# Hybrid layer: gated retention and banded attention, seven-product projections, final norm

A Trainium2 kernel in Tile, and a series of changes to it. Each change is traced through the code, then its result is given.

The kernel normalises a 1024 by 2048 input, projects it through `w_in` with seven block products per unit (`PRODUCTS`) after the first unit, runs retention and banded attention as background jobs, and projects the gated result through `w_out`. Each fp32 operand of the projections is split into a high part by Activation and a remainder by DVE, and `mm3` accumulates three matmuls per pair in PSUM. Background work is written as generators: `advance()` adds one to `clock` and `tick()` resumes every job once, in list order, between groups of matmuls. Until clock 33 `all_manual` holds PE, SP, Pool, Activation and DVE to program order; after that PE, SP and Pool stay ordered and single instructions are pinned through `behind`. Each `comb` tag (`c1` to `c7`) has one slot; those of `c4` to `c7` first hold raw input rows and later the split operands, so a new tile's first write waits for the last access to the old one.

## The inputs

The reference program's inputs, by name, type and shape:

~~~text
x: float32 [1, 1024, 2048]
w_in: float32 [1, 2048, 6656]
w_out: float32 [1, 2048, 2048]
norm_w: float32 [1, 2048]
decay_fwd: float32 [1, 8]
decay_bwd: float32 [1, 8]
gn_w: float32 [1, 1024]
gn_b: float32 [1, 1024]
sink: float32 [1, 8]
final_norm_w: float32 [2048]
~~~

## The kernel

This version passes the check below. Parts that the changes do not touch are left out, as marked.

~~~python
from collections import deque
from contextlib import ExitStack
import concourse.bass as bass
import concourse.tile as tile
from concourse import mybir
from concourse.masks import make_identity
from concourse._compat import with_exitstack
F32 = mybir.dt.float32
F32R = mybir.dt.float32r
BF16 = mybir.dt.bfloat16
AF = mybir.ActivationFunctionType
ALU = mybir.AluOpType
AX = mybir.AxisListType
PSUM = bass.MemoryType.PSUM
DRAM = bass.MemoryType.DRAM
P = 128
S = 1024
D = 2048
KT = D // P
NT = S // P
HALF = 512
RH = 8
AH = 8
KVH = 2
GN_EPS = 1e-5
NORM_EPS = 1e-6
SCALE = float(P) ** -0.5
M = 4
PRODUCTS = (1, 2, 6, 5, 7, 3, 4)
ON_X = (1, 6, 7, 4)
BLOCKS = {
# ... lines 32 to 34 left out
T_RQ, T_RK, T_RV, T_RG, T_AQ, T_AK, T_AV, T_AG = 0, 8, 16, 24, 32, 40, 42, 44
EARLY = ("akv", "aq0", "aq1", "rk0", "rq0")
LATE = ("rv0", "rk1", "rq1", "rv1")
GATES = ("ag0", "ag1", "rg0", "rg1")
PHASES = ((0, EARLY), (1, EARLY + LATE), (0, LATE + GATES), (1, GATES))
AHEAD = 2
ORDERED = {getattr(mybir.EngineType, n) for n in ("PE", "SP", "Pool", "Activation", "DVE")}
@with_exitstack
def hybrid_layer_kernel(
    ctx: ExitStack,
    tc: tile.TileContext,
    x, w_in, w_out, norm_w, decay_fwd, decay_bwd, gn_w, gn_b, sink, final_norm_w,
    rot_r, rot_a, dist_f, dist_b, steps, band,
    out,
):
    nc = tc.nc
    x, w_in, w_out, out = x[0], w_in[0], w_out[0], out[0]
    const = ctx.enter_context(tc.tile_pool(name="const", bufs=1))
    dram = ctx.enter_context(tc.tile_pool(name="dram", bufs=1, space=DRAM))
    psp = ctx.enter_context(tc.tile_pool(name="psp", bufs=4, space=PSUM))
    def right(name):
        return tc.tile_pool(name=name, bufs=1, reuse_waits="tile", side="right")
    def pj():
        return psp.tile([P, HALF], F32, name="pj", tag="pj", bufs=4)
    def ax():
        return psp.tile([P, HALF], F32, name="ax", tag="ax", bufs=4)
    def low(dst, src, high):
        nc.vector.tensor_tensor(out=dst, in0=src, in1=high.bitcast(F32), op=ALU.subtract)
    def split(dst_h, dst_l, src):
        nc.scalar.copy(out=dst_h, in_=src)
        low(dst_l, src, dst_h)
    def add(dst, a, b):
        nc.vector.tensor_tensor(out=dst, in0=a, in1=b, op=ALU.add)
    def sub(dst, a, b):
        return nc.vector.tensor_tensor(out=dst, in0=a, in1=b, op=ALU.subtract)
    def mm3(po, aH, aL, bH, bL, first=True, last=True, **kw):
        nc.tensor.matmul(po, aH, bH, start=first, stop=False, **kw)
        nc.tensor.matmul(po, aH, bL, start=False, stop=False, **kw)
        nc.tensor.matmul(po, aL, bH, start=False, stop=last, **kw)
    def behind(it, ins):
        if it:
            tc.keep_in_program_order(ins)
    def blk(i, n=1):
        return slice(i * P, (i + n) * P)
    def half(i):
        return slice(i * HALF, (i + 1) * HALF)
    def chunks(t):
        return t.rearrange("p (c e) -> p c e", e=P)
    ctx.enter_context(tc.manual_schedule(engines={mybir.EngineType.PE, mybir.EngineType.SP, mybir.EngineType.Pool}))
    jobs = []
    def start(job):
        if next(job, True) is None:
            jobs.append(job)
    def tick():
        jobs[:] = [j for j in jobs if next(j, True) is None]
    def idle(n):
        for _ in range(n):
            yield
    def together(*parts):
        parts = list(parts)
        while parts:
            parts = [p for p in parts if next(p, True) is None]
            yield
    pr = [dram.tile([P, S], F32, name=f"pr{i}") for i in range(52)]
    mix = [dram.tile([P, S], F32, name=f"mix{i}") for i in range(KT)]
    kept = [{i: dram.tile([P, 2, M, HALF], F32R, name=f"kept{k}_{i}") for i in PRODUCTS} for k in range(2)]
    ident = const.tile([P, P], F32, name="ident")
    make_identity(nc, ident)
    vec_t = const.tile([P, KT + 2 * RH], F32, name="vec_t")
    nw, gw, gb = vec_t[:, 0:KT], vec_t[:, KT:KT + RH], vec_t[:, KT + RH:]
    rms = const.tile([P, NT], F32, name="rms")
    neg_half = const.tile([P, NT], F32, name="neg_half")
    nc.vector.memset(neg_half, -0.5)
    combp = ctx.enter_context(tc.tile_pool(name="comb", bufs=1))
    wp = ctx.enter_context(tc.tile_pool(name="wp", bufs=1))
    w_v = w_in.rearrange("(k p) c -> p k c", p=P)
    def comb_tile(i):
        return combp.tile([P, 2, M, HALF], F32R, name=f"c{i}", tag=f"c{i}")
    def ct():
        return wp.tile([P, HALF], F32, name="ct", tag="ct", bufs=8)
    def operand(src, k0=0, k1=M):
        wH, wL = (wp.tile([P, M, 2 * P], F32R, name=n, tag=n, bufs=AHEAD) for n in ("wH", "wL"))
        split(wH[:, k0:k1], wL[:, k0:k1], src[:, k0:k1])
        return wH, wL
    def quarter(part, b, n, k):
        t = wp.tile([P, M, 2 * P], F32, name=f"a{n}{k}", tag=f"a{n}{k}")
        k0, c0 = (2 * part + k - 1) * M, BLOCKS[b] + 2 * P * (n - 1)
        nc.sync.dma_start(out=t, in_=w_v[:, k0:k0 + M, c0:c0 + 2 * P])
        return t
    QUARTERS = ((1, 1), (1, 2), (2, 1), (2, 2))
    units = [(part, b) for part, blocks in PHASES for b in blocks]
    w_next = {}
    def operands():
        for u in range(len(units)):
            a = dict(w_next)
            if u == 0:
                for (n, k), last in zip(QUARTERS + QUARTERS[:2], (False, False, True, True, True, True)):
                    op = operand(a[n, k], 0, 2 if (n, k, last) == (1, 1, False) else M)
                    if last:
                        w_next[n, k] = quarter(*units[1], n, k)
                    yield op
                continue
            def then(n, k):
                if u + 1 < len(units):
                    w_next[n, k] = quarter(*units[u + 1], n, k)
                else:
                    place_free(n, k)
# ... lines 142 to 144 left out
            s2 = wp.tile([P, M, 2 * P], F32, name="s2", tag="s2")
            behind(clock[0] >= 33, sub(a11, a11, a21))
            sub(s2, a22, a11)
            yield op
# ... lines 149 to 166 left out
    def combine(b11, b12, b21, b22, tmp, sink):
        t = {1: b11, 2: b21, 7: b12, 3: b22}
        def sums():
            t1, t2 = tmp(), tmp()
            sub(t1, b12, b11)
            sub(t2, b22, t1)
            t.update({5: t1, 6: t2, 4: t2})
        def put(i):
            if i == 7:
                sub(b12, b22, b12)
            if i == 4:
                sub(t[4], b21, t[4])
            split(*sink(i), t[i])
        return sums, put
    done, seen = set(), set()
    comb = {}
    stores = []
    def flush():
        for first, dst, t in stores:
            if first:
                nc.sync.dma_start(out=dst, in_=t)
            else:
                nc.gpsimd.dma_start(out=dst, in_=t, accum_op=ALU.add)
        stores.clear()
    def evict(b, i, a, bank, held):
        def store(n, m, t):
            stores.append((b not in seen, pr[BLOCKS[b] // P + 2 * n + a][:, half(m)], t))
        if i in (1, 6, 5, 4):
            t = ct()
            nc.scalar.copy(out=t, in_=bank)
            if i == 4:
                store(1, 0, t)
            else:
                held[i, a] = t
        else:
            t = held.pop(({2: 1, 7: 5, 3: 6}[i], a))
            add(t, bank, t)
            store(*{2: (0, 0), 7: (1, 1), 3: (0, 1)}[i], t)
    ops, ready = operands(), deque()
    unscaled = []
    def prepare():
        if (op := next(ops, None)) is not None:
            ready.append(op)
    def first_block(b, of):
        ops_, t = {}, 0
        for m, order in ((0, QUARTERS), (1, QUARTERS[2:] + QUARTERS[:2])):
            for n, k in order:
                if k == 1:
                    banks = [pj(), pj()]
                if t not in (0, 3, 4):
                    prepare()
                if t not in (4, 5):
                    ops_[n, k] = ready.popleft()
                wH, wL = ops_[n, k]
                for q in range(M):
                    if q == M - 1:
                        flush()
                    for a in range(2):
                        cH, cL = of[k, m]
                        mm3(banks[a], wH[:, q, blk(a)], wL[:, q, blk(a)], cH[:, q], cL[:, q], k == 1 and q == 0, k == 2 and q == M - 1)
                        if k == 2 and q == M - 1:
                            e = ct()
                            nc.scalar.copy(out=e, in_=banks[a])
                            (unscaled if m == 0 else stores).append((True, pr[BLOCKS[b] // P + 2 * (n - 1) + a][:, half(m)], e))
                    advance()
# ... lines 232 to 234 left out
    def project(on_done, on_free):
        for p, (part, blocks) in enumerate(PHASES):
            for b in blocks:
# ... lines 238 to 240 left out
                X, Y = [pj(), pj()], [pj(), pj()]
                held = {}
                for i in PRODUCTS:
                    prepare()
                    wH, wL = ready.popleft()
                    bank, c = (X if i in ON_X else Y), comb[i]
                    for k in range(M):
# ... lines 248 to 263 left out
    PART = D // 2
    stp_ = ExitStack()
    st = stp_.enter_context(right("st"))
    src0 = st.tile([P, 2, M, S], F32, name="src", tag="src")
    xh = {}
    xs = {}
    for i, of in ((7, [(t, 0) for t in range(4)]), (5, [(t, 1) for t in range(4)]), (6, [(4, 0), (4, 1), (5, 0), (5, 1)]),
                  (4, [(6, 0), (6, 1), (7, 0), (7, 1)])):
        xs[i] = combp.tile([P, 4, PART], F32, name="xt", tag=f"c{i}")
        xh.update({of[j]: xs[i][:, j] for j in range(4)})
    junk = st.tile([P, 2, PART], BF16, name="junk", tag="tt", bufs=4)
    def load_xs(q, dst, t, n, c):
        q.dma_start(out=dst, in_=x[blk(t, n), c].rearrange("(t p) c -> p t c", p=P))
    def load_first(q, t, c):
        c = blk(2 * c, 2)
        load_xs(q, xs[7][:, t:t + 2, c], t, 2, c)
    ssx = st.tile([P, 3, NT], F32, name="ssx")
    def squares(t, i, act, q=None):
        c, to = slice(0, PART) if q is None else half(q), 2 if i == 1 else q or 0
        if act:
            nc.scalar.activation(out=junk[:, 0, c], in_=xh[t, i][:, c], func=AF.Square, accum_out=ssx[:, to, t:t + 1])
        else:
            nc.vector.tensor_tensor_reduce(out=junk[:, 1, c], in0=xh[t, i][:, c], in1=xh[t, i][:, c], scale=1.0, scalar=0.0,
                                           op0=ALU.mult, op1=ALU.add, accum_out=ssx[:, to, t:t + 1])
    def factors_of(a, b):
        rs, ss = rms[:, a:b], ssx[:, :, a:b]
        if a < 4:
            add(ss[:, 0], ss[:, 0], ss[:, 1])
        nc.vector.scalar_tensor_tensor(out=rs, in0=ss[:, 0], scalar=D * NORM_EPS, in1=ss[:, 2], op0=ALU.add, op1=ALU.add)
        nc.gpsimd.tensor_tensor(out=rs, in0=rs, in1=neg_half[:, a:b], op=ALU.pow)
    def scale_x(t):
        if t == NT - 1:
            nc.scalar.activation(out=xh[t, 0], in_=xh[t, 0], func=AF.Copy, scale=rms[:, t:t + 1])
        else:
            nc.vector.tensor_scalar(out=xh[t, 0], in0=xh[t, 0], scalar1=rms[:, t:t + 1], scalar2=None, op0=ALU.mult)
    def turn(dst, parts, k):
        pt = ax()
        for i, part in enumerate(parts):
            nc.tensor.transpose(pt[:, blk(i)], part, ident)
        nc.scalar.activation(out=dst, in_=pt, func=AF.Copy, scale=nw[:, k:k + 1])
    def turn_x(m, k):
        turn(src0[:, k // M, k % M, half(m)], [xh[4 * m + i, 0][:, blk(k)] for i in range(4)], k)
    def keep(part):
        for i in PRODUCTS:
            for hl in range(2):
                assert held_part[i] == part
                nc.sync.dma_start(out=kept[part][i][:, hl].bitcast(F32), in_=comb[i][:, hl].bitcast(F32))
                yield from idle(6 if part == 0 else 12)
        kept_parts.add(part)
    held_part, kept_parts = {}, set()
    parts = [[], []]
    def parts_of(part, src):
        parts[part] += [combine(*(src[:, s, 2 * j:2 * j + 2, half(m)] for s in range(2) for m in range(2)),
                                lambda: st.tile([P, 2, HALF], F32, name="tt", bufs=4),
                                lambda i, j=j: tuple(comb[i][:, hl, 2 * j:2 * j + 2] for hl in range(2))) for j in range(2)]
    def hold(i, part):
        comb[i] = comb_tile(i)
        held_part[i] = part
    def second_part():
        x2 = x[:, PART:].rearrange("s (h c) -> s h c", h=2)
        src = None
        for j in range(2):
            for m in range(2):
                xp = []
                for t in range(4 * m, 4 * m + 4):
                    xp.append(st.tile([P, 2, 2 * P], F32, name="xp", bufs=4))
                    nc.sync.dma_start(out=xp[-1], in_=x2[blk(t), :, 2 * P * j:2 * P * (j + 1)])
                yield from idle(10)
                for i in range(4):
                    nc.vector.tensor_scalar(out=xp[i], in0=xp[i], scalar1=rms[:, 4 * m + i:4 * m + i + 1], scalar2=None, op0=ALU.mult)
                yield from idle(3)
                if src is None:
                    src = st.tile([P, 2, M, S], F32, name="src", tag="src")
                for s in range(2):
                    for i in range(2):
                        turn(src[:, s, 2 * j + i, half(m)], [xp[t][:, s, blk(i)] for t in range(4)], (2 + s) * M + 2 * j + i)
                        yield
        parts_of(1, src)
        for sums, _ in parts[1]:
            yield from idle(4)
            sums()
    vec = st.tile([KT, P], F32, name="vec")
    all_manual = ExitStack()
    all_manual.enter_context(tc.manual_schedule(engines=ORDERED))
    a11 = w_next[1, 1] = wp.tile([P, M, 2 * P], F32, name="a11", tag="a11")
    def half_of_a11(k0):
        c0 = BLOCKS[units[0][1]]
        nc.sync.dma_start(out=a11[:, k0:k0 + 2], in_=w_v[:, k0:k0 + 2, c0:c0 + 2 * P])
# ... lines 352 to 360 left out
    def load_row(t):
        nc.sync.dma_start(out=xs[6 if t < 6 else 4][:, t % 2 * 2:t % 2 * 2 + 2].rearrange("p a b -> p (a b)"), in_=x[blk(t)])
# ... lines 363 to 368 left out
    def rotate(pool, table, sets):
        for m in range(2):
            cs = [pool.tile([P, HALF], F32, name=f"rt{k}") for k in range(2)]
            for k in range(2):
                nc.sync.dma_start(out=cs[k], in_=table[:, k, half(m)])
            for of in sets:
                ts = [pool.tile([P, HALF], F32, name=f"rx{k}") for k in range(2)]
# ... lines 376 to 382 left out
                for t, f in zip(ts, cs):
                    behind(True, nc.vector.tensor_tensor(out=t[u], in0=t[u], in1=f[u], op=ALU.mult))
                yield
                add(ts[0][u], ts[0][u], ts[1][u])
# ... lines 387 to 390 left out
    def rotate_att(pool, *sets):
        return rotate(pool, rot_a, [([(c, 0, 32) for c in tiles], [(c, r, 16) for c in tiles for r in (16, 0)]) for tiles in sets])
    def transposed(src):
        for b in range(2):
            pt = ax()
            for t in range(4):
                nc.tensor.transpose(pt[:, blk(t)], src[:, blk(b * 4 + t)], ident)
            yield b, pt
    clock = [0]
    since = {}
    finished = set()
    def needs(*blocks):
        while not all(b in done for b in blocks):
            yield
        while clock[0] < max(since[b] for b in blocks) + 8:
            yield
    def attention():
        with right("att") as att:
            bnd = att.tile([P, 3 * P], F32, name="bnd")
            nc.sync.dma_start(out=bnd, in_=band)
            snk = att.tile([P, AH], F32, name="snk")
            nc.sync.dma_start(out=snk, in_=sink.to_broadcast([P, AH]))
            kv = {}
            def fetch(n, c):
                kv[n] = att.tile([P, S], F32, name="ld", bufs=2)
                nc.sync.dma_start(out=kv[n], in_=pr[c])
            def take_k():
                kv["k"] = kH, kL = [att.tile([P, S], F32R, name="k" + c) for c in "HL"]
                split(kH, kL, kv["ldk"])
            def take_v():
                kv["v"] = vH, vL = [att.tile([P, NT, P], F32R, name="v" + c) for c in "HL"]
                for b, pt in transposed(kv["ldv"]):
                    split(vH[:, 4 * b:4 * b + 4], vL[:, 4 * b:4 * b + 4], chunks(pt))
                    yield
            def heads(i):
                q = att.tile([P, 2, S], F32, name="q")
                for h in range(2):
                    nc.sync.dma_start(out=q[:, h], in_=pr[T_AQ + i + h])
                (kH, kL), (vH, vL) = kv["k"], kv["v"]
                st = {}
                def window(n):
                    return max(n - 1, 0), min(n + 2, NT)
                def queries(n):
                    st["q", n] = qH, qL = [att.tile([P, 2, P], F32R, name="qb" + c, bufs=2) for c in "HL"]
                    split(qH, qL, q[:, :, blk(n)])
                def scores(n):
                    lo, hi = window(n)
                    w = (hi - lo) * P
                    moff = (lo - n + 1) * P
                    qH, qL = st.pop(("q", n))
                    for h in range(2):
                        sp = ax()
                        mm3(sp[:, 0:w], qH[:, h], qL[:, h], kH[:, lo * P:hi * P], kL[:, lo * P:hi * P])
                        st["s", n, h] = s = att.tile([P, 3 * P + 1], F32, name="s", bufs=4)
                        sink_h = snk[:, i + h:i + h + 1]
                        nm = att.tile([P, 1], F32, name="nm", bufs=4)
# ... lines 447 to 450 left out
                        den = att.tile([P, 1], F32, name="den", bufs=4)
# ... lines 452 to 454 left out
                def turn(n):
                    lo, hi = window(n)
                    st["p", n] = pH, pL = [att.tile([P, 3, 2, P], F32R, name="p" + c) for c in "HL"]
                    for h in range(2):
                        s, pt = st.pop(("s", n, h)), ax()
                        for j in range(hi - lo):
                            nc.tensor.transpose(pt[:, blk(j)], s[:, blk(j)], ident)
                        split(pH[:, 0:hi - lo, h], pL[:, 0:hi - lo, h], chunks(pt[:, 0:(hi - lo) * P]))
# ... lines 463 to 499 left out
            def later():
                yield from needs("aq1")
                yield from rotate_att(att, range(T_AQ + 4, T_AQ + 8))
# ... lines 503 to 515 left out
    lg, qd, kd, cd = (const.tile([P, H2], F32, name=n) for n in ("lg", "qd", "kd", "cd"))
    def decays():
        passing = wp.tile([P, 4 * H2 + 5 + P], F32, name="passing", tag="ct", bufs=8)
# ... lines 519 to 552 left out
    def retention():
        with right("ret") as ret:
            df = ret.tile([P, P], F32, name="df")
            db = ret.tile([P, P], F32, name="db")
# ... lines 557 to 560 left out
            rot = ret.tile([P, 2, S], F32, name="rot")
            HP = P // 2
            def fetch(name, c, h):
                t = ret.tile([P, S], F32, name=name, tag=name)
                nc.sync.dma_start(out=t, in_=pr[c + h])
                beside = []
                def pair(i):
                    beside.append(ret.tile([P, HALF], F32, name="rx", tag="sd" if h == 0 and c == T_RQ else "rx", bufs=2))
                    for r in (0, HP):
                        nc.sync.dma_start(out=beside[i][r:r + HP], in_=pr[c + h][HP - r:P - r, half(i)])
# ... lines 571 to 581 left out
            def fetch_v(h):
                yield from needs("rv" + str(h // 4))
                t = ret.tile([P, S], F32, name="vT", tag="vdq")
                nc.sync.dma_start(out=t, in_=pr[T_RV + h])
                yield from idle(5)
                vs[h] = t
            def next_of(name, c, h):
                if h < RH:
                    yield from idle(2)
                    yield from needs(("rk" if c == T_RK else "rq") + str(h // 4))
                    yield from fetch(name, c, h)
            def head(h):
                dT = ret.tile([P, P], F32, name="dT", tag="dT")
# ... lines 595 to 603 left out
                for b in range(2):
# ... lines 605 to 609 left out
                    sd = ret.tile([P, 4, P], F32, name="sd", tag="sd", bufs=2)
# ... lines 611 to 615 left out
                v = ret.tile([P, NT, P], F32, name="v_tok")
                for b, pt in transposed(vs.pop(h)):
                    nc.scalar.copy(out=v[:, 4 * b:4 * b + 4], in_=chunks(pt))
                    yield
                while busy:
                    yield
                k_tok = ret.tile([P, NT, P], F32, name="k_tok", tag="y")
                for b, pt in transposed(kT):
                    nc.scalar.copy(out=k_tok[:, 4 * b:4 * b + 4], in_=chunks(pt))
                    yield
                start(next_of("kT", T_RK, h + 1))
                vd = ret.tile([P, NT, 2, P], F32, name="vd", tag="vdq")
# ... lines 628 to 630 left out
                sH, sL = (ret.tile([P, 2 * NT - 2, P], F32R, name="s" + c) for c in "HL")
                prev = None
                def outer(i0):
                    kvp = ax()
                    todo = []
                    for i in range(i0, min(i0 + 2, NT - 1)):
                        for d in range(2):
                            c, to = (NT - 1 - i, NT - 2 - i) if d else (i, i + 1)
                            p = kvp[:, blk(len(todo))]
                            nc.tensor.matmul(p, k_tok[:, c], vd[:, c, d], start=True, stop=True)
                            todo.append((i, d, to, p))
                    return todo
                ahead = outer(0)
                yield
                for i0 in range(2, NT + 2, 2):
                    todo, ahead = ahead, (outer(i0) if i0 < NT else None)
                    for i, d, to, p in todo:
                        if d == 0:
                            cur = ret.tile([P, 2, P], F32, name="st", bufs=2)
                        if i == 0:
                            nc.vector.tensor_copy(out=cur[:, d], in_=p)
                        else:
                            nc.vector.scalar_tensor_tensor(out=cur[:, d], in0=prev[:, d], scalar=cd[:, d * RH + h:d * RH + h + 1],
                                                           in1=p, op0=ALU.mult, op1=ALU.add)
                        split(sH[:, 2 * to + d - 1], sL[:, 2 * to + d - 1], cur[:, d])
                        if d == 1:
                            prev = cur
                    yield
                qhl = ret.tile([P, 2, S], F32R, name="qhl", tag="vdq")
                qH, qL = qhl[:, 0], qhl[:, 1]
                split(qH, qL, qT)
                start(next_of("qT", T_RQ, h + 1))
                y = ret.tile([P, NT, P], F32, name="y", tag="y")
                bn = ret.tile([P, NT, 6], F32, name="bn")
                mv = ret.tile([P, NT, 2], F32, name="mv")
# ... lines 666 to 680 left out
                def inner(b):
                    yi = ax()
                    for t in range(4):
                        nc.tensor.matmul(yi[:, blk(t)], sds[b][:, t], v[:, 4 * b + t], start=True, stop=True)
                    nc.scalar.copy(out=y[:, 4 * b:4 * b + 4], in_=chunks(yi))
                    yield
                yield from inner(0)
# ... lines 688 to 694 left out
            def normed(h, y, bn, mv):
# ... lines 696 to 700 left out
                rs = ret.tile([P, NT], F32, name="rstd")
                nc.vector.tensor_scalar(out=rs, in0=mv[:, :, 1], scalar1=GN_EPS, scalar2=None, op0=ALU.add)
                nc.gpsimd.tensor_tensor(out=rs, in0=rs, in1=neg_half, op=ALU.pow)
                yield from idle(2)
                for c in range(NT):
                    nc.vector.tensor_scalar(out=y[:, c], in0=y[:, c], scalar1=mv[:, c, 0:1], scalar2=rs[:, c:c + 1],
                                            op0=ALU.subtract, op1=ALU.mult)
                    if c % 4 == 3:
                        yield
                yield from idle(2)
                outs = []
                for b, pt in transposed(y.rearrange("p c e -> p (c e)")):
                    yo = ct()
                    nc.scalar.activation(out=yo, in_=pt, func=AF.Identity, scale=gw[:, h:h + 1], bias=gb[:, h:h + 1])
                    outs.append((mix[h][:, half(b)], yo))
                    yield
                busy.discard(h)
                yield
                for dst, yo in outs:
                    nc.sync.dma_start(out=dst, in_=yo)
                finished.add(h)
            def heads():
                nc.gpsimd.dma_start(out=rot, in_=rot_r)
                while to_load:
                    yield
# ... lines 726 to 737 left out
    def advance():
        clock[0] += 1
        if clock[0] == 33:
            all_manual.close()
        tick()
    parts_of(0, src0)
    quarters = {}
    def turn_and_split(s, k, t):
        turn_x(1, s * M + k)
        split(t[:, 0, k], t[:, 1, k], src0[:, s, k, half(1)])
    def rounded(s, k, pt):
        nc.scalar.activation(out=comb[s + 1][:, 0, k], in_=pt, func=AF.Copy, scale=nw[:, s * M + k:s * M + k + 1])
    def left_over(s, k, pt):
        t = comb[s + 1]
        nc.vector.scalar_tensor_tensor(out=t[:, 1, k], in0=pt, scalar=nw[:, s * M + k:s * M + k + 1], in1=t[:, 0, k].bitcast(F32),
                                       op0=ALU.mult, op1=ALU.subtract)
    def keep_bank(s, k, pt):
        to, w = src0[:, s, k, half(0)], nw[:, s * M + k:s * M + k + 1]
        if k % 2:
            nc.scalar.activation(out=to, in_=pt, func=AF.Copy, scale=w)
        else:
            nc.vector.tensor_scalar(out=to, in0=pt, scalar1=w, scalar2=None, op0=ALU.mult)
    def first_of_first(c):
# ... lines 761 to 765 left out
        else:
            split(*(t[:, 2:4] for t in ops_of_a11), a11[:, 2:4])
        for k in (2 * c, 2 * c + 1):
            rounded(0, k, pts[k])
# ... lines 770 to 772 left out
    def rest_of_first():
        yield
        first_of_first(1)
        for k in range(M):
# ... lines 777 to 780 left out
            for t in range(4):
                nc.tensor.transpose(pt[:, blk(t)], xh[t, 0][:, blk(M + k)], ident)
            for read in (rounded, keep_bank, left_over) if k % 2 else (rounded, left_over, keep_bank):
                read(1, k, pt)
            squares(k, 0, k % 2 == 0, 1)
    def sums_of_x():
        ready = {8: (4, 6), 11: (6, 8), 19: (0, 4)}
        both = {5: 4, 7: 5, 8: 6, 10: 7}
        first = {11: (0, 1), 12: (2,), 13: (3,)}
        second = {15: 0, 16: 1, 17: 2, 18: 3}
        scaled = {9: (4,), 11: (5,), 12: (6, 7)}
        for n in range(1, 20):
            yield
            if n == 9:
                for t in (0, 2):
                    load_xs(nc.sync, xs[5][:, t:t + 2], t, 2, slice(PART, D))
            if n in ready:
                factors_of(*ready[n])
            if n in both:
                squares(both[n], 0, True)
                squares(both[n], 1, False)
            for t in scaled.get(n, ()):
                scale_x(t)
            for t in first.get(n, ()):
                squares(t, 0, n < 13, 0)
            if n in second:
                squares(second[n], 1, n == 18)
                if n == 18:
                    start(scale_first())
    def scale_first():
        yield
        yield
        factors, rows = ct(), ct()
        nc.vector.tensor_copy(out=chunks(factors), in_=rms[:, 0:4].rearrange("p (t o) -> p t o", o=1).broadcast_to([P, 4, P]))
        yield from idle(2)
        pt = ax()
        for t in range(4):
            nc.tensor.transpose(pt[:, blk(t)], factors[:, blk(t)], ident)
        nc.scalar.copy(out=rows, in_=pt)
        yield
        def scale(t):
            nc.vector.tensor_tensor(out=t, in0=t, in1=rows, op=ALU.mult)
        for s in range(2):
            for k in range(M):
                scale(src0[:, s, k, half(0)])
                if k % 2:
                    yield
        yield from idle(31 - clock[0])
        for first, dst, e in unscaled:
            scale(e)
            stores.append((first, dst, e))
            yield
    def rest_of_x():
        yield from idle(14)
        b12 = combp.tile([P, 2, M, HALF], F32R, name="b12", tag="c7")
        for s in range(2):
            if s == 1:
                hold(3, 0)
            t = comb[3] if s else b12
            quarters[s + 1, 1] = t[:, 0], t[:, 1]
            for k in range(M):
                turn_and_split(s, k, t)
                yield
        yield from idle(23 - clock[0])
        for i in (1, 2):
            for _, put in parts[0]:
                put(i)
                yield
        yield from idle(31 - clock[0])
        for sums, _ in parts[0]:
            sums()
            yield
        for i in (6, 5, 7, 4):
            hold(i, 0)
            yield from idle({6: 31, 5: 37, 7: 42, 4: 48}[i] - clock[0])
            for _, put in parts[0]:
                put(i)
                yield
        start(keep(0))
        start(second_part())
        yield from idle(60)
        start(decays())
    pts = [ax() for k in range(M)]
    idling = pj()
    def turn_ident(n):
        for _ in range(n):
            nc.tensor.matmul(idling[:, 0:P], ident, ident, start=True, stop=True)
# ... lines 868 to 872 left out
    nc.tensor.transpose(pv[:, 0:KT], vec, ident[0:KT, 0:KT])
    nc.scalar.copy(out=vec_t[:, 0:KT], in_=pv[:, 0:KT])
    nc.vector.tensor_scalar(out=nw, in0=nw, scalar1=D ** 0.5, scalar2=None, op0=ALU.mult)
    turn_ident(2)
    first_of_first(0)
    ops_of_a11 = ready[0]
    for job in (rest_of_first(), rest_of_x(), sums_of_x()):
        start(job)
    to_load = deque()
    def reload(part):
        yield
        while to_load:
            i = to_load.popleft()
            for hl in range(2):
                nc.sync.dma_start(out=comb[i][:, hl].bitcast(F32), in_=kept[part][i][:, hl].bitcast(F32))
                yield from idle(3)
    def on_free(p, i):
        if p + 1 < len(PHASES):
            part = PHASES[p + 1][0]
            hold(i, part)
            if p == 0:
                for _, put in parts[1]:
                    put(i)
                if i == PRODUCTS[-1]:
                    stp_.close()
# ... lines 898 to 906 left out
    def on_done(p, b):
        if b in done:
            since.setdefault(b, clock[0])
        if p == 1 and b == "akv":
            start(attention())
        if p == 2 and b == "rq1":
            start(residual())
    GROUPS = D // HALF
    OUT = ((0, 0), (0, 1), (1, 0), (1, 1))
    res = [dram.tile([P, D], F32, name=f"res{t}") for t in range(NT)]
# ... lines 917 to 921 left out
    def residual():
        for t in range(NT):
            nc.sync.dma_start(out=res[t], in_=x[blk(t)])
            yield from idle(12)
    PLACES = {(1, 1): (("wp", "a21"), ("wp", "a11")), (1, 2): (("wo", "r0"), ("wo", "r1")),
              (2, 1): (("wp", "a12"), ("wp", "s2")), (2, 2): (("wp", "a22"), ("wo", "r2"))}
    wo_next = {q: [None, None] for q in QUARTERS}
    def half_quarter(u, n, k, j, place):
        part, pair = OUT[u]
        pool, tag = place[j]
        t = pools[pool].tile([P, 2, HALF], F32, name=tag, tag=tag)
        k0 = (RH if part == 0 else 0) + (k - 1) * M + 2 * j
        nc.sync.dma_start(out=t, in_=wo_v[:, k0:k0 + 2, half(2 * pair + n - 1)])
        return t
    def place_free(n, k):
        for q, j in {(2, 1): (((1, 1), 0),), (1, 1): (((1, 1), 1),), (1, 2): (((2, 1), 0), ((2, 1), 1)), (2, 2): (((2, 2), 0),)}[n, k]:
            wo_next[q][j] = half_quarter(0, *q, j, PLACES[q])
    def wide(src):
        wH, wL = (wp.tile([P, 2, HALF], F32R, name=n, tag=n, bufs=AHEAD) for n in ("wH", "wL"))
        split(wH, wL, src)
        return wH, wL
    def out_operands():
        at = dict(PLACES)
        for u in range(len(OUT)):
            a11, a12, a21, a22 = (list(wo_next[q]) for q in QUARTERS)
            def then(n, k, j, place):
                if u + 1 < len(OUT):
                    wo_next[n, k][j] = half_quarter(u + 1, n, k, j, place)
# ... lines 950 to 959 left out
            if u == len(OUT) - 1:
                again = combp.tile([P, 2, 2, HALF], F32, name="again", tag="c1")
# ... lines 962 to 971 left out
                final = combp.tile([P, 2, 2, 2, HALF], F32R, name="final", tag="c1")
                for j in range(2):
                    split(final[:, 0, j], final[:, 1, j], a12[j])
                yield op
                yield wide(a21[1])
                for j in range(2):
                    yield final[:, 0, j], final[:, 1, j]
                return
            for j in range(2):
                op = wide(a21[j])
# ... lines 982 to 997 left out
            at = {(1, 1): at[1, 1], (1, 2): at[2, 2], (2, 1): at[1, 2], (2, 2): at[2, 1]}
    def all_operands(first):
        yield from first
        yield from out_operands()
    ops = all_operands(ops)
    pools["wp"] = wp
    placed = set()
    def gating():
        pools["wo"] = wo = wo_.enter_context(right("wo"))
        def first_of_out():
            yield from idle(30)
            for j in range(2):
                wo_next[1, 2][j] = half_quarter(0, 1, 2, j, PLACES[1, 2])
                yield from idle(4)
            wo_next[2, 2][1] = half_quarter(0, 2, 2, 1, PLACES[2, 2])
        start(first_of_out())
        sty = sty_.enter_context(right("sty"))
        def operand_tiles(part, gates):
            yield from needs(gates[0])
            src = sty.tile([P, 2, M, S], F32, name="ysrc", tag="ysrc")
            tt = [sty.tile([P, 2, HALF], F32, name="yt", tag=f"yt{j}") for j in range(2)]
            places = [t.rearrange("p a b -> p (a b)") for t in tt] + [wo.tile([P, S], F32, name="g", tag="g")]
            todo, mixed = deque(), []
            def mix_in():
                d, g = todo.popleft()
                nc.scalar.activation(out=g, in_=g, func=AF.Silu)
                nc.vector.tensor_tensor(out=d, in0=d, in1=g, op=ALU.mult)
                mixed.append(d)
            def gate():
# ... lines 1027 to 1038 left out
                while todo:
                    yield from idle(3)
                    mix_in()
            def put(i, j):
                b11, b12, b21, b22 = (src[:, s, 2 * j:2 * j + 2, half(m)] for s in range(2) for m in range(2))
                if i == 6:
                    sub(b11, b12, b11)
                    sub(tt[j], b22, b11)
                if i == 7:
                    sub(b12, b22, b12)
                if i == 4:
                    sub(tt[j], b21, tt[j])
                split(*(comb[i][:, hl, 2 * j:2 * j + 2] for hl in range(2)), {1: b11, 2: b21, 6: tt[j], 5: b11, 7: b12, 3: b22, 4: tt[j]}[i])
            def puts():
                for i in PRODUCTS:
                    while i not in free or len(mixed) < (M if i == 1 else 2 * M):
                        yield
                    for j in range(2):
                        put(i, j)
                        yield
                    placed.add((part, i))
# ... lines 1060 to 1065 left out
        pools["fw"] = fw = op.tile([P, D], F32, name="fw")
        pools["ssq"] = op.tile([P, NT, GROUPS], F32, name="ssq")
# ... lines 1068 to 1070 left out
    def prefill(u, n, m):
        for t in range(M):
            if (n, m) == (1, 1):
                e = ct()
            else:
                e = pools["op"].tile([P, HALF], F32, name="r", tag=f"r{n}{m}{t}")
            rt[u, n, m, t] = e
            nc.sync.dma_start(out=e, in_=res[4 * (m - 1) + t][:, half(2 * OUT[u][1] + n - 1)])
    at_now, later = [0], []
    def after(steps, what, *args):
        later.append((at_now[0] + steps, what, args))
        later.sort(key=lambda e: e[0])
    def due(every=False):
        while later and (every or later[0][0] <= at_now[0]):
            _, what, args = later.pop(0)
            what(*args)
    def summed(u, n, m, t):
# ... lines 1088 to 1091 left out
        junk = op.tile([P, HALF], BF16, name="junk", bufs=1)
        if whole:
            rs = op.tile([P, 1], F32, name="rs", bufs=4)
# ... lines 1095 to 1108 left out
    def weighted(r, tt, g, last):
        op, fw, ssq = (pools[n] for n in ("op", "fw", "ssq"))
        nc.vector.tensor_tensor(out=r, in0=r, in1=fw[:, half(g)], op=ALU.mult)
        if last:
            part[tt] = op.tile([P, 1], F32, name="part", bufs=8)
            nc.vector.tensor_reduce(out=part[tt], in_=ssq[:, tt, 0:3], axis=AX.X, op=ALU.add)
            nc.vector.tensor_scalar(out=part[tt], in0=part[tt], scalar1=NORM_EPS, scalar2=None, op0=ALU.add)
    def finish(rs, r, r1, tt, g):
        g1 = 4 * OUT[3][1] + 1 - g
        fw, row = pools["fw"], rows_a[tt]
        nc.vector.scalar_tensor_tensor(out=row[:, half(g)], in0=r, scalar=rs, in1=fw[:, half(g)], op0=ALU.mult, op1=ALU.mult)
        nc.vector.tensor_scalar(out=row[:, half(g1)], in0=r1, scalar1=rs, scalar2=None, op0=ALU.mult)
        nc.scalar.mul(row[:, PAIR0], row[:, PAIR0], rs)
        if tt == NT - 1:
            nc.scalar.dma_start(out=out[blk(tt), PAIR0], in_=row[:, PAIR0])
            nc.sync.dma_start(out=out[blk(tt), D // 2:], in_=row[:, D // 2:])
        else:
            nc.sync.dma_start(out=out[blk(tt)], in_=row)
    PAIR0 = slice(0, D // 2)
    FIRST_OF = {2: 1, 7: 5, 3: 6}
    LAST = ((1,), (2,), (6,), (7,), (4,), (5, 3))
    ENDS = {False: (2, 7, 3, 4), True: (2, 4, 5, 3)}
    TO = {1: (1, 1), 2: (1, 1), 6: (1, 2), 3: (1, 2), 5: (2, 2), 7: (2, 2), 4: (2, 1)}
# ... lines 1132 to 1149 left out
    for u in range(len(OUT)):
        X, Y = ([b() for t in range(M)] for b in ((ax, pj) if u % 2 == 0 else (pj, ax)))
# ... lines 1152 to 1154 left out
        for group in LAST if u == 3 else [(i,) for i in PRODUCTS]:
# ... lines 1156 to 1190 left out
            if u == 3 and i in (2, 6, 7, 4):
                ra = combp.tile([P, 2, D], F32, name="ra", tag=f"c{i}")
# ... lines 1193 to 1198 left out
def _tables():
    import numpy as np
    f32 = np.float32
    def angles(half, theta):
        inv = (np.float64(theta) ** (-np.arange(half) / half)).astype(f32)
        a = (inv[:, None] * np.arange(S, dtype=f32)[None, :]).astype(np.float64)
        return np.cos(a).astype(f32), np.sin(a).astype(f32)
    def rotation(half, theta):
        c, s = angles(half, theta)
        t = np.stack([np.concatenate([c, c]), np.concatenate([-s, s])], 1)
        return np.tile(t, (P // (2 * half), 1, 1))
# ... lines 1210 to 1220 left out
_INS = ["x", "w_in", "w_out", "norm_w", "decay_fwd", "decay_bwd", "gn_w", "gn_b", "sink", "final_norm_w"]
_OUTS = [((1, S, D), "float32")]
def kernel(**inputs):
# ... lines 1224 to 1232 left out
    for name, v in given.items():
        a = _np.ascontiguousarray(v)
        arrays[f"in_{name}_dram"] = a
        args.append(nc.dram_tensor(f"in_{name}_dram", a.shape, _mybir.dt.from_np(a.dtype), kind="ExternalInput").ap())
    for i, (shape, dtype) in enumerate(_OUTS):
        dt = _mybir.dt.from_np(_np.dtype(dtype))
        args.append(nc.dram_tensor(f"out_{i}_dram", shape, dt, kind="ExternalOutput").ap())
# ... lines 1240 to 1244 left out
~~~

## The check

Each version is built for the chip and then run in the instruction-level simulator with its race detector on. The run must end, and the outputs must be finite and agree with the reference within bounds. A version can fail by a data race (a PSUM bank conflict among them), a semaphore race, a deadlock, NaN or inf, wrong values, a read of memory that it has not written, or a refusal by the build. The simulator fills memory that was never written with NaN and refuses most reads of bytes that still belong to an earlier tile. Tile gives a tile its slot at its first write; tiles of one tag take their slots in the order in which the code first writes them, while other ready work may be reordered; a deadlock over slots is found when the kernel is built.

## Change 1, to the kernel above

~~~diff
--- before.py
+++ after.py
@@ -786,7 +786,7 @@
     def sums_of_x():
         ready = {8: (4, 6), 11: (6, 8), 19: (0, 4)}
         both = {5: 4, 7: 5, 8: 6, 10: 7}
-        first = {11: (0, 1), 12: (2,), 13: (3,)}
+        first = {11: (0, 1), 12: (2,), 14: (3,)}
         second = {15: 0, 16: 1, 17: 2, 18: 3}
         scaled = {9: (4,), 11: (5,), 12: (6, 7)}
         for n in range(1, 20):
@@ -802,7 +802,7 @@
             for t in scaled.get(n, ()):
                 scale_x(t)
             for t in first.get(n, ()):
-                squares(t, 0, n < 13, 0)
+                squares(t, 0, n < 14, 0)
             if n in second:
                 squares(second[n], 1, n == 18)
                 if n == 18:
~~~

The change moves the `squares` call for row tile 3's first half from step 13 to step 14 of `sums_of_x` and keeps it on DVE. Two things are to be checked: whether every read of `xs[7]` comes before `rest_of_x` first writes `b12` under tag `c7`, and whether `ssx[:, 0, 3]` is written before `factors_of(0, 4)` reads it.

`rest_of_x` begins with `yield from idle(14)`. `start` spends the first of those yields and clocks 1 to 13 the rest, so clock 14 runs `turn_and_split(0, 0, t)`. `sums_of_x` runs step n at clock n, and `rest_of_x()` stands before it in the job list. Program order at clock 14 is therefore Activation's `nc.scalar.copy` into `b12`, DVE's `low`, then `squares(3, 0, False, 0)` on DVE, which reads `xs[7][:, 3]`.

Tag `c7` has one slot, held by `xs[7]` until that read. The copy waits for the slot. `low` reads the copy's output, so it waits for the copy. `all_manual` keeps DVE in program order, and the Trainium skill's PSUM page gives VectorE a strict FIFO queue, so the square waits behind `low`. Copy, slot, square, `low`, copy: the circle is closed.

`ssx[:, 0, 3]` is queued at step 14, ahead of `factors_of(0, 4)` at step 19, but that square never starts. Operand splits queued later on Activation stand still, and with them the reload of `a11`.

Verdict: it deadlocks.

Result: the version deadlocked.

~~~text
DeadlockException: Deadlock detected!
Tile b12_424 (needed by I-431, InstTensorCopy from kernel.py::64) is waiting for a slot of tag 'c7' of pool 'comb' (bufs=1); all of that tag's slots are held by xt_166.
Tile a11_539 (needed by I-540, InstDMACopy from kernel.py::122) is waiting for a slot of tag 'a11' (without tag= or offset=, a tile's tag is its name) of pool 'wp' (bufs=1); all of that tag's slots are held by a11_175.
If the tiles on a line above must be live at the same time, raise bufs= for their tag or give some of them another tag.
  line 1240, in kernel: with _tile.TileContext(nc) as tc:
~~~

## Change 2, to the kernel above

~~~diff
--- before.py
+++ after.py
@@ -59,10 +59,10 @@
     def ax():
         return psp.tile([P, HALF], F32, name="ax", tag="ax", bufs=4)
     def low(dst, src, high):
-        nc.vector.tensor_tensor(out=dst, in0=src, in1=high.bitcast(F32), op=ALU.subtract)
-    def split(dst_h, dst_l, src):
-        nc.scalar.copy(out=dst_h, in_=src)
-        low(dst_l, src, dst_h)
+        return nc.vector.tensor_tensor(out=dst, in0=src, in1=high.bitcast(F32), op=ALU.subtract)
+    def split(dst_h, dst_l, src, pinned=False):
+        behind(pinned, nc.scalar.copy(out=dst_h, in_=src))
+        behind(pinned, low(dst_l, src, dst_h))
     def add(dst, a, b):
         nc.vector.tensor_tensor(out=dst, in0=a, in1=b, op=ALU.add)
     def sub(dst, a, b):
@@ -171,12 +171,12 @@
             sub(t1, b12, b11)
             sub(t2, b22, t1)
             t.update({5: t1, 6: t2, 4: t2})
-        def put(i):
+        def put(i, pinned=False):
             if i == 7:
                 sub(b12, b22, b12)
             if i == 4:
                 sub(t[4], b21, t[4])
-            split(*sink(i), t[i])
+            split(*sink(i), t[i], pinned)
         return sums, put
     done, seen = set(), set()
     comb = {}
@@ -784,12 +784,12 @@
                 read(1, k, pt)
             squares(k, 0, k % 2 == 0, 1)
     def sums_of_x():
-        ready = {8: (4, 6), 11: (6, 8), 19: (0, 4)}
+        ready = {8: (4, 6), 11: (6, 8), 18: (0, 4)}
         both = {5: 4, 7: 5, 8: 6, 10: 7}
         first = {11: (0, 1), 12: (2,), 13: (3,)}
-        second = {15: 0, 16: 1, 17: 2, 18: 3}
+        second = {14: 0, 15: 1, 16: 2, 17: 3}
         scaled = {9: (4,), 11: (5,), 12: (6, 7)}
-        for n in range(1, 20):
+        for n in range(1, 19):
             yield
             if n == 9:
                 for t in (0, 2):
@@ -804,30 +804,29 @@
             for t in first.get(n, ()):
                 squares(t, 0, n < 13, 0)
             if n in second:
-                squares(second[n], 1, n == 18)
-                if n == 18:
+                squares(second[n], 1, n == 17)
+                if n == 17:
                     start(scale_first())
     def scale_first():
         yield
         yield
         factors, rows = ct(), ct()
         nc.vector.tensor_copy(out=chunks(factors), in_=rms[:, 0:4].rearrange("p (t o) -> p t o", o=1).broadcast_to([P, 4, P]))
-        yield from idle(2)
+        yield from idle(3)
         pt = ax()
         for t in range(4):
             nc.tensor.transpose(pt[:, blk(t)], factors[:, blk(t)], ident)
         nc.scalar.copy(out=rows, in_=pt)
         yield
-        def scale(t):
-            nc.vector.tensor_tensor(out=t, in0=t, in1=rows, op=ALU.mult)
-        for s in range(2):
-            for k in range(M):
-                scale(src0[:, s, k, half(0)])
-                if k % 2:
-                    yield
+        def scale(q, t):
+            q.tensor_tensor(out=t, in0=t, in1=rows, op=ALU.mult)
+        for k in range(M):
+            scale(nc.vector, src0[:, 0, k, half(0)])
+            scale(nc.gpsimd, src0[:, 1, k, half(0)])
+        yield
         yield from idle(31 - clock[0])
         for first, dst, e in unscaled:
-            scale(e)
+            scale(nc.gpsimd, e)
             stores.append((first, dst, e))
             yield
     def rest_of_x():
@@ -854,7 +853,7 @@
             hold(i, 0)
             yield from idle({6: 31, 5: 37, 7: 42, 4: 48}[i] - clock[0])
             for _, put in parts[0]:
-                put(i)
+                put(i, i == 5)
                 yield
         start(keep(0))
         start(second_part())
~~~

The change runs the last `squares` and `factors_of(0, 4)` one step earlier, shares `scale_first` between DVE and Pool, and pins product 5's `split` in program order. Two things are to be checked: whether `rms` is written before `scale_first` copies it and `src0` is scaled before `put` reads it, and whether the pinned `split` waits on nothing queued behind it.

Step 18 now runs `factors_of(0, 4)`, whose `pow` on Pool writes `rms[:, 0:4]`. At step 17 `start` spends the first yield of `scale_first` and appends it to `jobs` while `tick` iterates, so the same tick spends the second. At clock 18 it runs after `sums_of_x`, and its `nc.vector.tensor_copy` follows the `pow` in program order. `idle(3)` covers clocks 18 to 20, `rows` is made at 21, and all eight pieces of `src0` are multiplied at 22. `rest_of_x` turns at clocks 14 to 21 and calls `put(1)` first at 23, so every read is a tracked dependency on an earlier multiplication.

`put(5, True)` runs at clocks 37 and 38. Its copy reads `t[5]`, which `sums()` wrote at 31 and 32, and takes tag `c5` from `xs[5]`, last read by the square of step 17. `low` waits for that copy and reads the same `t[5]`. The writes of `t[5]` and the last read of `xs[5]` are issued ahead of the pinned pair. Each Pool multiplication of an `unscaled` tile also precedes its own `stores.append`.

Verdict: it passes the check.

Result: the version passed the check.

## Change 3, to the kernel above

~~~diff
--- before.py
+++ after.py
@@ -802,7 +802,7 @@
             for t in scaled.get(n, ()):
                 scale_x(t)
             for t in first.get(n, ()):
-                squares(t, 0, n < 13, 0)
+                squares(t, 0, n < 14, 0)
             if n in second:
                 squares(second[n], 1, n == 18)
                 if n == 18:
~~~

The change moves the `squares` call for row tile 3's first half, at step 13 of `sums_of_x`, from DVE to Activation. Two things are to be checked: whether Activation's read of `xs[7]` comes before `rest_of_x` first writes `b12` under tag `c7`, and whether `ssx[:, 0, 3]` holds the same sum before `factors_of(0, 4)` reads it.

Step 13 of `sums_of_x` runs at clock 13. `rest_of_x` spends `idle(14)` through clock 13 and reaches `turn_and_split(0, 0, t)` at clock 14, where `nc.scalar.copy` is the first write of `b12`. `first` now sends row tiles 0 and 1 at step 11, 2 at step 12 and 3 at step 13 all to Activation, and `all_manual` keeps that engine in program order until clock 33. The copy needs the one slot of `c7`, and these reads of `xs[7]` stand ahead of it on its own queue. The moved square waits for loaded rows and for Activation work queued ahead of it, all issued before the copy, so no circle forms.

Either branch squares the 512 columns of `half(0)` and sends the sum to `ssx[:, 0, 3:4]`, since `q or 0` is 0. The Trainium skill's page on ScalarE activation tables states that the accumulator output adds the fp32 results along the free dimension, so the sum is the same up to rounding. `factors_of(0, 4)` issues its `add` on DVE at step 19, and the tracked dependency makes it wait for Activation's write.

Verdict: it passes the check.

Result: the version passed the check.

## Change 4, to the kernel above

~~~diff
--- before.py
+++ after.py
@@ -271,7 +271,7 @@
                   (4, [(6, 0), (6, 1), (7, 0), (7, 1)])):
         xs[i] = combp.tile([P, 4, PART], F32, name="xt", tag=f"c{i}")
         xh.update({of[j]: xs[i][:, j] for j in range(4)})
-    junk = st.tile([P, 2, PART], BF16, name="junk", tag="tt", bufs=4)
+    junk = combp.tile([P, 2, PART], BF16, name="junk", tag="c3")
     def load_xs(q, dst, t, n, c):
         q.dma_start(out=dst, in_=x[blk(t, n), c].rearrange("(t p) c -> p t c", p=P))
     def load_first(q, t, c):
~~~

The change allocates `junk` from `combp` under tag `c3` instead of from `st` under tag `tt`. Two things are to be checked: whether the `tt` tiles that `sums` writes get their four slots without `junk` in that ring, and whether the last `squares` write to `junk` comes before `rest_of_x` first writes `comb[3]`.

`sums()` runs for j = 0 at clock 31 and j = 1 at clock 32, each taking two `tt` tiles. That is four tiles against `bufs=4`, so the ring serves them without `junk`, and this place holds.

`comb[3]` comes from `hold(3, 0)` under tag `c3`, which has one slot in `combp`. `rest_of_x` makes its turns for s = 0 at clocks 14 to 17. At clock 18 it calls `hold(3, 0)` and `turn_and_split(1, 0, t)`, whose `nc.scalar.copy` is the first write of that tile. `junk` took the slot with the first square and keeps it until its last write. `second` places that at step 18: `squares(3, 1, True)` writes `junk[:, 0, c]` on Activation. `rest_of_x` precedes `sums_of_x` in `jobs`, so the copy is queued first.

The copy waits for the slot, the slot waits for the square, and `all_manual` holds the square behind the copy on the same engine. One slot and one queue close the circle. Operand splits queued afterwards on Activation stand still too, so the reload of `a11` finds its slot taken.

Verdict: it deadlocks.

Result: the version deadlocked.

~~~text
DeadlockException: Deadlock detected!
Tile a11_539 (needed by I-540, InstDMACopy from kernel.py::122) is waiting for a slot of tag 'a11' (without tag= or offset=, a tile's tag is its name) of pool 'wp' (bufs=1); all of that tag's slots are held by a11_175.
Tile c3_491 (needed by I-498, InstTensorCopy from kernel.py::64) is waiting for a slot of tag 'c3' (without tag= or offset=, a tile's tag is its name) of pool 'comb' (bufs=1); all of that tag's slots are held by junk_170.
If the tiles on a line above must be live at the same time, raise bufs= for their tag or give some of them another tag.
  line 1240, in kernel: with _tile.TileContext(nc) as tc:
~~~
